# A change to a kernel

A Trainium2 kernel in Tile. Each change is traced through the code before it is run; then its result is given, and at the end why.

## The inputs

From the reference program:

~~~python
D_MODEL = 1024
BATCH = 1
SEQ = 128
DEPTH = 2
DEC_BATCH = 1
DEC_SEQ = 512
PAST_LEN = 128
GRID_W = 64
ROPE_BASE = 10000.0
EPS = 1e-6
Q_BLOCK = 128
CHUNK = 128
D_FF = 4 * D_MODEL
N_MOD = 6
H_A = 4
NOPE_A = 64
ROPE_A = 32
V_A = 64
Q_RANK = 256
KV_RANK = 128
H_B = 4
DH_B = 32
H_C = 8
P_C = 64
N_C = 64
G_C = 2
CONV_K = 5
D_INNER = H_C * P_C
CONV_DIM = D_INNER + 2 * G_C * N_C
SPLIT_SIZES = (Q_RANK, KV_RANK, ROPE_A, H_B * 2 * DH_B, H_B * 2 * DH_B, H_B * 2 * DH_B, D_INNER, CONV_DIM, 2 * H_C)
D_IN_PROJ = sum(SPLIT_SIZES)
MIX_WIDTH = H_A * V_A + H_B * 2 * DH_B + D_INNER
kernel_name = 'hybrid_mla_diff_ssd_flow_step'
~~~

The reference program's inputs, by name, type and shape:

~~~text
x_prompt: float32 [1, 128, 1024]
x_sample: float32 [1, 512, 1024]
cache_mla_ckv: float32 [1, 2, 128, 128]
cache_mla_krope: float32 [1, 2, 128, 32]
cache_diff_k: float32 [1, 2, 128, 4, 64]
cache_diff_v: float32 [1, 2, 128, 4, 64]
state_ssm: float32 [1, 2, 2, 8, 64, 64]
c: float32 [1, 1024]
c_ctx: float32 [1024]
norm1_g: float32 [2, 1024]
norm2_g: float32 [2, 1024]
w_ada: float32 [2, 1024, 6144]
b_ada: float32 [2, 6144]
w_in: float32 [2, 1024, 2480]
w_out: float32 [2, 1024, 1024]
mla_q_norm_g: float32 [2, 256]
mla_kv_norm_g: float32 [2, 128]
w_uq: float32 [2, 256, 384]
w_ukv: float32 [2, 128, 512]
mla_qk_norm_q: float32 [2, 96]
mla_qk_norm_k: float32 [2, 96]
diff_q_norm_g: float32 [2, 32]
diff_k_norm_g: float32 [2, 32]
diff_lq1: float32 [2, 32]
diff_lk1: float32 [2, 32]
diff_lq2: float32 [2, 32]
diff_lk2: float32 [2, 32]
diff_subln_g: float32 [2, 64]
ssm_conv_w: float32 [2, 5, 768]
ssm_conv_b: float32 [2, 768]
ssm_A_log: float32 [2, 2, 8]
ssm_dt_bias: float32 [2, 2, 8]
ssm_D: float32 [2, 8]
ssm_norm_g: float32 [2, 512]
w_ff1: float32 [2, 1024, 4096]
w_ff2: float32 [2, 4096, 1024]
~~~

## The kernel

This version passes the check below. Parts that the changes do not touch are left out, as marked.

~~~python
import contextlib
import math
from contextlib import ExitStack
import numpy as np
import concourse.bass as bass
import concourse.bacc as bacc
import concourse.tile as tile
from concourse import mybir
from concourse.bass_utils import run_bass_kernel_spmd
F32 = mybir.dt.float32
F32R = mybir.dt.float32r
AF = mybir.ActivationFunctionType
ALU = mybir.AluOpType
AX = mybir.AxisListType
PSUM = bass.MemoryType.PSUM
MARK = None
P = 128
D = 1024
KD = D // P
NCTX = 128
NLAT = 512
T = NCTX + NLAT
NT = T // P
HT = T // 2
DEPTH = 2
EPS = 1e-6
D_FF = 4096
GRID_W = 64
H_A, NOPE, ROPE, V_A = 4, 64, 32, 64
QK_A = NOPE + ROPE
H_B, DH = 4, 32
H_C, P_C, N_C, G_C, CONV_K = 8, 64, 64, 2, 5
D_INNER = H_C * P_C
C_CQ, C_CKV, C_KR, C_DQ, C_DK, C_DV, C_Z, C_XBC, C_DT = 0, 256, 384, 416, 672, 928, 1184, 1696, 2464
VEC = {}
ROW = {}
def _table(tab, items):
    off = 0
    for name, n in items:
        tab[name] = (off, n)
        off += n
    return off
NVEC = _table(VEC, [("g1", 8), ("g2", 8), ("bada", 48), ("gq", 2), ("gkv", 1), ("convw", 30), ("convb", 6), ("gsub", 1), ("gssm", 4)])
NROW = _table(ROW, [("qkq", 96), ("qkk", 96), ("dqg", 32), ("dkg", 32), ("lq1", 32), ("lk1", 32), ("lq2", 32),
                    ("lk2", 32), ("alog", 16), ("dtb", 16), ("dd", 8)])
UNIT = {}
def _units():
    items = []
    for nm_ in ("dq", "dk"):
        for hf in range(2):
            items.append((f"{nm_}{hf}", 4 * 256))
    for hf in range(2):
        items.append((f"dv{hf}", 4 * 272))
    for j in range(6):
        items.append((f"xbc{j}", 1024))
    for hf in range(2):
        items.append((f"z0{hf}", 4 * 256))
    for hf in range(2):
        items.append((f"z1{hf}", 4 * 288))
    for j in range(3):
        items.append((f"c{j}", 1024))
    items.append(("wuq", 2 * 384))
    items.append(("wukv", 512))
    for m in range(8):
        items.append((f"wo1_{m}", 6 * 128))
    for h in range(2):
        items.append((f"wo2_{h}", 4 * 2 * 128))
    for q in range(4):
        for m in range(8):
            items.append((f"f1_{q}_{m}", 1024))
        for m in range(8):
            items.append((f"f2_{q}_{m}", 1024))
    return items
NW = _table(UNIT, _units())
SLOT = 1152
GW = T + 2
ADA_T = [(0, 5)] + [(1, j) for j in (1, 0, 2, 3, 4, 5)]
NG, NX, NXS = 44, 7, 8
NWR, NWH, NWL = 2, 3, 2
def build(nc, tc, a, ctx):
    vec, act, pool, pe = nc.vector, nc.scalar, nc.gpsimd, nc.tensor
    cp = ctx.enter_context(tc.tile_pool(name="cp", bufs=1))
    sp = ctx.enter_context(tc.tile_pool(name="sp", bufs=1))
    wp = ctx.enter_context(tc.tile_pool(name="wp", bufs=3))
    psp = ctx.enter_context(tc.tile_pool(name="psp", bufs=1, space=PSUM))
    dp = ctx.enter_context(tc.tile_pool(name="dp", bufs=1, space=bass.MemoryType.DRAM))
    def mark(s):
        if MARK:
            MARK(nc, s)
    @contextlib.contextmanager
    def after(ins):
        with ExitStack() as st_:
            for i_ in ins:
                st_.enter_context(tc.issue_after(i_.ins))
            yield
    def ahead(n):
        return tc.high_priority(offset=n) if n else contextlib.nullcontext()
    uid = [0]
    def nm(s):
        uid[0] += 1
        return f"{s}_{uid[0]}"
    def size(shape):
        n = 1
        for s in shape[1:]:
            n *= s
        return n
    def G(shape, dt=F32, name="g"):
        assert size(shape) <= GW, shape
        return sp.tile(list(shape), dt, tag="G", name=nm(name), bufs=NG)
    def X(shape, dt=F32, name="t"):
        assert size(shape) <= 648, shape
        return sp.tile(list(shape), dt, tag="X", name=nm(name), bufs=NX)
    def Y(shape, dt=F32, name="t"):
        assert size(shape) <= 512, shape
        return sp.tile(list(shape), dt, tag="Y", name=nm(name), bufs=NXS)
    def S(shape, tag, bufs=2, dt=F32):
        return sp.tile(list(shape), dt, tag=tag, name=nm(tag), bufs=bufs)
    def PA(name="pa"):
        return psp.tile([P, 2, 512], F32, tag="pa", name=nm(name), bufs=2)
    def PB(name="pb"):
        return psp.tile([P, 512], F32, tag="pb", name=nm(name), bufs=3)
    def PF(name="pf"):
        return psp.tile([P, 512], F32, tag="pf", name=nm(name), bufs=1)
    def f(ap):
        return ap.bitcast(F32)
    class Part:
        def __init__(self, gen, n, front=0):
            self.gen, self.n, self.k, self.live, self.front = gen, n, 0, True, front
        def step(self):
            try:
                with ahead(self.front):
                    next(self.gen)
                self.k += 1
            except StopIteration:
                self.live = False
    def weave(need, *more):
        parts = list(need) + list(more)
        while any(p.live for p in need):
            e = min((p for p in parts if p.live), key=lambda p: (p.k + 0.5) / p.n)
            e.step()
    class Lag:
        def __init__(self, n):
            self.n, self.q = n, []
        def add(self, fn):
            self.q.append(fn)
            while len(self.q) > self.n:
                self.q.pop(0)()
        def flush(self):
            while self.q:
                self.q.pop(0)()
                yield
    def skewed(gens):
        live, gens = [], list(gens)
        while gens or live:
            if gens:
                live.append(gens.pop(0))
            for g in list(live):
                if next(g, live) is live:
                    live.remove(g)
                yield
    masksr = cp.tile([P, 5, P], F32R, name="masksr")
    identr = cp.tile([P, P], F32R, name="identr")
    ident, ones = f(identr), f(masksr[:, 4])
    never = cp.tile([P, 2, P], F32R, name="never")
    blk2 = cp.tile([P, 2], F32, name="blk2")
    kinds = cp.tile([P, 13], F32, name="kinds")
    vecs = cp.tile([P, DEPTH, NVEC], F32, name="vecs")
    sc = cp.tile([P, KD, 2], F32, name="sc")
    sct = cp.tile([P, KD, 2], F32, name="sct")
# ... lines 170 to 172 left out
    xsave = dp.tile([P, KD, T], F32, name="xsave")
    def load_x(src, k, q=nc.sync):
        x[k] = G([P, T], name="x")
        q.dma_start(x[k], src[:, k])
    pool.memset(ones, 1.0)
    mhalf = cp.tile([P, 32], F32, name="mhalf")
    pool.memset(mhalf, -0.5)
    M_LF, M_LB, M_SF, M_SB = range(4)
    def V(l, name, i=0, n=1):
        o = VEC[name][0] + i
        return vecs[:, l, o:o + n]
# ... lines 184 to 186 left out
    def rsqrt(v, n):
        r = S([P, n], f"r{n}", 4)
        pool.tensor_tensor(out=r, in0=v, in1=mhalf[:, :n], op=ALU.pow)
        return r
    def raw_weights(l, name):
        off, n = UNIT[name]
        raw = wp.tile([P, SLOT], F32, tag="wr", name=nm("wr"), bufs=NWR)
        nc.sync.dma_start(raw[:, :n], a["W"][l, :, off:off + n])
        return raw
    def split(raws, n, eng=vec):
        hi = wp.tile([P, SLOT], F32R, tag="wh", name=nm("wh"), bufs=NWH)
        lo = wp.tile([P, SLOT], F32R, tag="wl", name=nm("wl"), bufs=NWL)
        w = n // len(raws)
        for i, r in enumerate(raws):
            cs = slice(i * w, (i + 1) * w)
            act.copy(out=hi[:, cs], in_=r[:, :w])
            eng.tensor_tensor(out=lo[:, cs], in0=r[:, :w], in1=f(hi[:, cs]), op=ALU.subtract)
        return hi, lo
    class Weights:
        def __init__(self, l, names, ahead, raws={}):
            self.l, self.names, self.ahead, self.raws, self.made = l, names, ahead, raws, {}
            self.pos = 0
        def __call__(self, name):
            end = min(self.names.index(name) + 1 + self.ahead, len(self.names))
            while self.pos < end:
                n = self.names[self.pos]
                raws = self.raws.get(n) or [raw_weights(self.l, n)]
                self.made[n] = split(raws, UNIT[n][1], pool if n in ON_POOL else vec)
                self.pos += 1
            return self.made[name]
    def evac_split(hi, lo, src):
        act.copy(out=hi, in_=src)
        vec.tensor_tensor(out=lo, in0=src, in1=f(hi), op=ALU.subtract)
    def halves(ps):
        return [(ps[:, h, :HT], slice(h * HT, (h + 1) * HT)) for h in range(2)]
    def fm(outs, hi, lo, xh, xl, ks, first, last):
        for i, k in enumerate(ks):
            wh, wl = hi[:, i * P:(i + 1) * P], lo[:, i * P:(i + 1) * P]
            for w, xx, s, e in ((wh, xh, k == first, False), (wh, xl, False, False), (wl, xh, False, k == last)):
                for o, ts in outs:
                    pe.matmul(o, w, xx[k][:, ts], start=s, stop=e)
    def fm_unit(hi, lo, xh, xl, cut=None):
        ps = PA("fm")
        fm((cut or halves)(ps), hi, lo, xh, xl, range(KD), 0, KD - 1)
        return ps
    PIECES = ((0, 0, 128, 0, 0), (0, 128, 320, 128, 1), (1, 0, 320, 320, 1))
    v2 = lambda t_: t_.rearrange("p (h t) -> p h t", h=2)
    mods = [cp.tile([P, 6, KD, 2], F32, name=f"mod{l}") for l in range(DEPTH)]
    amul = [cp.tile([P, 2, KD, 2], F32, name=f"amul{l}") for l in range(DEPTH)]
    shh = [cp.tile([P, 2, KD, 2], F32R, name=f"shh{l}") for l in range(DEPTH)]
    shl = [cp.tile([P, 2, KD, 2], F32R, name=f"shl{l}") for l in range(DEPTH)]
    def ada_finish(l, j, ps, ms=slice(0, KD)):
        n = ms.stop - ms.start
        b = V(l, "bada", j * 8 + ms.start, n)
        vec.tensor_tensor(out=mods[l][:, j, ms], in0=ps, in1=b.unsqueeze(2).to_broadcast([P, n, 2]), op=ALU.add)
        if j in (1, 4):
            g = V(l, "g1" if j == 1 else "g2", ms.start, n)
            vec.scalar_tensor_tensor(out=amul[l][:, j // 4, ms], in0=mods[l][:, j, ms], scalar=1.0,
                                     in1=g.unsqueeze(2).to_broadcast([P, n, 2]), op0=ALU.add, op1=ALU.mult)
        if j in (0, 3):
            evac_split(shh[l][:, j // 3, ms], shl[l][:, j // 3, ms], mods[l][:, j, ms])
    sch = cp.tile([P, KD, 4], F32R, name="sch")
    scz = cp.tile([P, KD, 4], F32R, name="scz")
# ... lines 250 to 253 left out
    class AdaPE:
        def __init__(self, l, j, on_pool):
            self.l, self.j, self.n, self.raws, self.on_pool = l, j, 0, [], on_pool
        def fetch(self):
            h = len(self.raws) // KD
            for k in range(KD):
                self.raws.append(G([P, 512], name="war"))
                c = self.j * 1024 + h * 512
                nc.sync.dma_start(self.raws[-1], a["w_ada"][k * P:(k + 1) * P, c:c + 512])
        def step(self, n=1):
            for _ in range(n):
                if self.n == 2 * KD:
                    return
                h, k = divmod(self.n, KD)
                if k == 0:
                    self.ps = PB("adap")
                raw = self.raws[self.n]
                hi, lo = Y([P, 512], F32R, name="wah"), Y([P, 512], F32R, name="wal")
                act.copy(out=hi, in_=raw)
                (pool if self.n in self.on_pool else vec).tensor_tensor(out=lo, in0=raw, in1=f(hi), op=ALU.subtract)
                pe.matmul(self.ps[:4], sch[:, k, :], hi, start=(k == 0), stop=False)
                pe.matmul(self.ps[:4], scz[:, k, :], lo, start=False, stop=(k == KD - 1))
                self.n += 1
                if k == KD - 1:
                    self.half(h)
        def half(self, h):
            pt = PB("adat")
            row = X([4, 512], name="adarow")
            act.copy(out=row, in_=self.ps[:4])
            for m in range(4):
                pe.transpose(pt[:, 4 * m:4 * m + 4], row[:, m * P:(m + 1) * P], ident[:4, :4])
            p4 = pt[:, :16].rearrange("p (m q v) -> p m q v", q=2, v=2)
            sm = S([P, 4, 2], "adah", 2)
            act.copy(out=sm, in_=p4[:, :, 1])
            vec.tensor_tensor(out=sm, in0=p4[:, :, 0], in1=sm, op=ALU.add)
            ada_finish(self.l, self.j, sm, slice(4 * h, 4 * h + 4))
    def ada_dve(l, j):
        def fetch(i):
            qr, k2 = divmod(i, 4)
            raw = Y([P, 2, 256], name="wa")
            nc.sync.dma_start(raw, a["w_ada"][k2 * 256:(k2 + 1) * 256, j * 1024 + qr * 256:j * 1024 + (qr + 1) * 256]
                              .rearrange("(k p) c -> p k c", p=P))
            return raw
        pt = S([P, 8, 2], "adapt", 2)
        raws = [fetch(0), fetch(1)]
        def columns(qr, acc):
            pp = PB("adad")
            for m in range(2):
                for v in range(2):
                    c = 2 * m + v
                    pe.matmul(pp[:, c:c + 1], acc[:, v, m * P:(m + 1) * P], ones[:, 0:1], start=True, stop=True)
            act.copy(out=pt[:, qr * 2:qr * 2 + 2], in_=pp[:, :4].rearrange("p (m v) -> p m v", v=2))
# ... lines 306 to 333 left out
        yield
    def ada_all(items):
        for l, j in items:
            for _ in ada_dve(l, j):
                mark("fill")
                yield
                mark("fill")
    def ada_rows(items):
        mark("fill")
        row = [[Y([P, 512], name="crow") for _ in range(2)] for _ in range(2)]
# ... lines 344 to 351 left out
        def fetch(i):
            l, j, m, h = units[i]
            raw = Y([P, 512], name="wa")
            nc.sync.dma_start(raw, a["w_adaT"][ADA_T.index((l, j)), m, :, h * 512:(h + 1) * 512])
            return raw
# ... lines 357 to 378 left out
    class Norm:
        def __init__(self, early=True):
            self.zh, self.zl, self.early = [], [], early
        def square(self, k, eng=pool):
            sq = X([P, T], name="nsq")
            if self.early:
                act.activation(out=sq, in_=x[k], func=AF.Square)
            else:
                pool.tensor_tensor(out=sq, in0=x[k], in1=x[k], op=ALU.mult)
            if k == 0:
                self.acc = sq
            else:
                eng.tensor_tensor(out=self.acc, in0=self.acc, in1=sq, op=ALU.add)
# ... lines 392 to 404 left out
        def rows(self):
            pss = PB("nss")
            for t in range(NT):
                ts = slice(t * P, (t + 1) * P)
                pe.matmul(pss[:, t:t + 1], self.acc[:, ts], ones[:, 0:1], start=True, stop=True)
            v = S([P, NT], "v5", 2)
            vec.tensor_scalar(out=v, in0=pss[:, :NT], scalar1=1.0 / D, scalar2=EPS, op0=ALU.mult, op1=ALU.add)
            self.r = rsqrt(v, NT)
        def spread(self):
            R = S([P, T], "nR", 1)
            for t0, t1 in ((0, 4), (4, 5)):
                pr = PB("nrb")
                for t in range(t0, t1):
                    o = (t - t0) * P
                    pe.matmul(pr[:, o:o + P], self.r[:, t:t + 1].to_broadcast([P, P]), ident, start=True, stop=True)
                act.copy(out=R[:, t0 * P:t1 * P], in_=pr[:, :(t1 - t0) * P])
            self.R = R
        def out(self, ps):
            fl = ps.rearrange("p h t -> p (h t)")
            t_ = (X if self.early else G)([P, T], name="un")
            vec.tensor_tensor(out=v2(t_), in0=fl[:, 2:1022].rearrange("p (h t) -> p h t", h=2)[:, :, :HT],
                              in1=v2(self.R), op=ALU.mult)
            if not self.early:
                return t_, None
            b = S([P, 2], "bsh", 3)
            act.copy(out=b, in_=ps[:, 0, 0:2])
            return t_, b
    def residual(l, j, m, ps, hs=(0, 1)):
        for h, c0, c1, t0, v in PIECES:
            if h in hs:
                n = c1 - c0
                src = ps[:, h, c0:c1] if len(hs) == 2 else ps[:, c0:c1]
                vec.scalar_tensor_tensor(out=x[m][:, t0:t0 + n], in0=src, scalar=mods[l][:, j, m, v:v + 1],
                                         in1=x[m][:, t0:t0 + n], op0=ALU.mult, op1=ALU.add)
    def zhalves(ps, c=0):
        return [(ps[:, 0, c:HT + 2], slice(c, HT + 2)), (ps[:, 1, :HT], slice(HT + 2, T + 2))]
    def first_units(W, names, nrm, then=None, late=None):
        ps = [PA("fm") for _ in names]
# ... lines 443 to 457 left out
    def load_rows(l):
        rows = S([P, NROW], "rows", 1)
        nc.sync.dma_start(rows, a["rows"][l])
        return rows
    def mixing(l, nrm, fill, late=None, raws={}):
        scA, scB = QK_A ** -0.5, DH ** -0.5
        W = Weights(l, ["xbc0", "xbc1", "xbc2", "xbc3", "dv0", "dv1", "xbc4", "xbc5"] + ORDER, 0 if late else 1, raws)
        rows = load_rows(l) if l else rows0
        def R(name, i=0, n=None):
            o, m = ROW[name]
            return rows[:, o + i:o + i + (m if n is None else n)]
# ... lines 469 to 474 left out
        def padded(ps, z=None):
# ... lines 476 to 500 left out
            def finish():
                mark(f"{l}xbc")
                th = X([P, 648], name="cth")
                act.activation(out=th[:, :644], in_=cv[:, :644], func=AF.Tanh)
                so = G([P, T], name="xs")
                for o, c, n in ((0, 0, NCTX), (NCTX, NCTX + 4, NLAT)):
                    vec.scalar_tensor_tensor(out=so[:, o:o + n], in0=th[:, c:c + n], scalar=1.0, in1=cv[:, c:c + n],
                                             op0=ALU.add, op1=ALU.mult)
                xs[j] = so
# ... lines 510 to 529 left out
        W.ahead = 1
# ... lines 531 to 538 left out
        ps = [PA("fm") for _ in range(2)]
# ... lines 540 to 579 left out
        def tables(gname, off, tag):
            tcg = S([P, NT, 32], tag + "c", 1)
            tsg = S([P, NT, 32], tag + "s", 1)
            g = R(gname, off, 32)
            pool.tensor_tensor(out=tcg, in0=ropec, in1=g.unsqueeze(1).to_broadcast([P, NT, 32]), op=ALU.mult)
            for hv in range(2):
                for pr_ in range(2):
                    d0, s0 = 16 * hv + 8 * pr_, 16 * hv + 8 * (1 - pr_)
                    pool.tensor_tensor(out=tsg[:, :, d0:d0 + 8], in0=ropes[:, :, d0:d0 + 8],
                                       in1=g[:, s0:s0 + 8].unsqueeze(1).to_broadcast([P, NT, 8]), op=ALU.mult)
            return tcg, tsg
# ... lines 591 to 607 left out
        TP = ((0, 1), (2, 3), (4,))
# ... lines 609 to 682 left out
        for _ in parts:
# ... lines 684 to 736 left out
                        def later(h=h, i=i, key=key, n=n, box=box):
                            mark(lab)
                            pt = PB("stkT")
                            for m in range(2):
                                for t in range(n):
                                    c = (2 * m + t) * P
                                    pe.matmul(pt[:96, c:c + P], box[:, t, m], identr, start=True, stop=True)
                            st_ = G([96, 2, 2, P], F32R, name="stk")
                            act.copy(out=st_[:, :, :n], in_=pt[:96].rearrange("p (m t c) -> p m t c", m=2, t=2)[:, :, :n])
                            stacks[h, key, i] = st_
# ... lines 747 to 783 left out
        def projections():
            for what in PORDER:
                if what == "z":
                    yield from gate(0, ["z00", "z01"], 256)
                    yield from gate(1, ["z10", "z11"], 288)
                elif what == "dq":
                    yield from dqk(["dq0", "dq1"], tq, qB, False)
                elif what == "dk":
                    yield from dqk(["dk0", "dk1"], tk, kB, True)
                else:
                    yield from lowrank()
        mCh, mCl = [], []
        def ssd():
            lab = f"{l}ssd"
            mark(lab)
            NB = NT * 16
# ... lines 800 to 827 left out
            def transposed(c):
                ptx = PB("xT")
                for j in range(4):
                    pe.transpose(ptx[:, j * P:(j + 1) * P], xs[j][:, chunk(c)], ident)
                xtm[c] = G([P, 512], name="xtm")
                act.copy(out=xtm[c], in_=ptx)
                ptb = PB("bT")
                pe.transpose(ptb[:, :P], bT[:, chunk(c)], ident)
                bps[c] = Y([P, P], name="bp")
                act.copy(out=bps[c], in_=ptb[:, :P])
# ... lines 838 to 903 left out
            def weighted(c):
                xw = []
                for g in range(2):
                    xw.append(Y([P, 2, 4, 64], name="xw"))
                    for d in range(2):
                        pool.tensor_tensor(out=xw[g][:, d], in0=xtm[c][:, g * 256:(g + 1) * 256].rearrange("p (h q) -> p h q", h=4),
                                           in1=wst[:, c, d * 8 + g * 4:d * 8 + g * 4 + 4].unsqueeze(2).to_broadcast([P, 4, 64]),
                                           op=ALU.mult)
                return xw
            def states(c, xw):
                mark(lab)
                pst = PB("st")
                for g in range(2):
                    gs = slice(g * 64, g * 64 + 64)
                    pe.matmul(pst[gs], bps[c][:, gs], xw[g].rearrange("p d h q -> p (d h q)"), start=True, stop=True)
                st[c] = G([P, 512], name="st")
                act.copy(out=st[c], in_=pst)
# ... lines 921 to 952 left out
            def begin(c):
                mark(lab)
                cbm[c] = Y([P, 2, P], name="cbm")
                for g in range(2):
                    gs = slice(g * 64, g * 64 + 64)
                    pcb = PB("cb")
                    pe.matmul(pcb[:, :P], bT[gs, chunk(c)], cT[gs, chunk(c)], start=True, stop=True)
                    act.copy(out=cbm[c][:, g], in_=pcb[:, :P])
# ... lines 961 to 976 left out
            def diag(c, g):
                mark(lab)
                if g == 0:
                    py[c] = PF("yd")
                for h in range(4):
                    os_ = slice((g * 4 + h) * 64, (g * 4 + h) * 64 + 64)
                    pe.matmul(py[c][:, os_], eg[c, g][:, h], xtm[c][:, os_], start=True, stop=True)
# ... lines 984 to 1005 left out
            def gated(c):
                mark(lab)
                y = ys[c]
                sq = X([P, 512], name="ysq")
                ss = S([P, 1], "yss", 2)
                act.activation(out=sq, in_=y, func=AF.Square, accum_out=ss)
                vv = S([P, 1], "yvv", 2)
                vec.tensor_scalar(out=vv, in0=ss, scalar1=1.0 / D_INNER, scalar2=EPS, op0=ALU.mult, op1=ALU.add)
                r = rsqrt(vv, 1)
                act.activation(out=y, in_=y, func=AF.Copy, scale=r)
# ... lines 1016 to 1042 left out
            mCl.extend(G([P, T], F32R, name="mCl") for _ in range(4))
            def out(pt, j, src, ts):
                g_ = V(l, "gssm", j)
                act.activation(out=mCh[j][:, ts], in_=src, func=AF.Copy, scale=g_)
                vec.scalar_tensor_tensor(out=mCl[j][:, ts], in0=src, scalar=g_, in1=f(mCh[j][:, ts]),
                                         op0=ALU.mult, op1=ALU.subtract)
# ... lines 1049 to 1064 left out
        def qk_finish(xn, t, gname, tabs, out):
            g = R(gname, 0, NOPE)
            vec.tensor_tensor(out=out[:, :, :NOPE], in0=xn[:, :, :NOPE],
                              in1=g.unsqueeze(1).to_broadcast([P, 4, NOPE]), op=ALU.mult)
            tmp = X([P, 4, 32], name="ropetmp")
            rope_add(out[:, :, NOPE:], xn[:, :, NOPE:], tabs, t, 4, tmp)
# ... lines 1071 to 1171 left out
        KT = [2, 3, 4, 5, 1]
        def softmax(ps_view, ov, two, su):
            nb = S([P, 1], "nb", 4)
            with ahead(A_MAX):
                vec.tensor_reduce(out=nb, in_=ps_view, axis=AX.XY if two else AX.X, op=ALU.max, negate=True)
            with ahead(A_EXP):
                act.activation(out=ov, in_=ps_view, func=AF.Exp, bias=nb, accum_out=su)
        def pv(probs, vt, h, evac, lab):
            pc_ = [None] * 5
            for i in range(6):
                mark(lab)
                if i < 5:
                    pt_ = PB("pT")
                    with ahead(A_PT):
                        for q in range(4):
                            pe.transpose(pt_[:, q * P:(q + 1) * P], probs[q][:, i * P:(i + 1) * P], ident)
                        pc_[i] = Y([P, 512], name="pT")
                        act.copy(out=pc_[i], in_=pt_)
                if i:
                    if i == 1:
                        po = PB("po")
                    kt = KT[i - 1]
                    for q in range(4):
                        pe.matmul(po[:, q * 64:(q + 1) * 64], pc_[i - 1][:, q * P:(q + 1) * P],
                                  vt[kt // 2][:, kt % 2, h],
                                  start=(i == 1 and q == 0), stop=(i == 5 and q == 3))
                if i == 5:
                    evac(po[:, :256].rearrange("p (t d) -> p t d", d=64))
                yield
        def pv_ctx(probs, vt, evac, lab):
            mark(lab)
            pt_ = PB("pTc")
            for h in range(4):
                pe.transpose(pt_[:, h * P:(h + 1) * P], probs[h], ident)
            pc_ = Y([P, 512], name="pT")
            act.copy(out=pc_, in_=pt_)
            yield
            mark(lab)
            po = PB("poc")
            for h in range(4):
                pe.matmul(po[:, h * 64:(h + 1) * 64], pc_[:, h * P:(h + 1) * P], vt[0][:, 0, h],
                          start=True, stop=True)
            evac(po[:, :256].rearrange("p (h d) -> p h d", d=64))
            yield
        def turned(o, j, scale=None):
            mixh[j], mixl[j] = G([P, T], F32R, name="mixh"), G([P, T], F32R, name="mixl")
            for t0, t1 in ((0, 4), (4, 5)):
                pt_ = PB("oT")
                for t in range(t0, t1):
                    pe.transpose(pt_[:, (t - t0) * P:(t - t0 + 1) * P], o[:, t], ident)
                ts = slice(t0 * P, t1 * P)
                src = pt_[:, :(t1 - t0) * P]
                if scale is None:
                    evac_split(mixh[j][:, ts], mixl[j][:, ts], src)
                else:
                    act.activation(out=mixh[j][:, ts], in_=src, func=AF.Copy, scale=scale)
                    vec.scalar_tensor_tensor(out=mixl[j][:, ts], in0=src, scalar=scale, in1=f(mixh[j][:, ts]),
                                             op0=ALU.mult, op1=ALU.subtract)
        def attention(scores_ctx, scores, make_pv_ctx, make_pv, lab, close=None):
            live = []
            def pvstep(n):
                while n and live:
                    try:
                        next(live[0])
                        n -= 1
                    except StopIteration:
                        live.pop(0)
            fins = []
            def finish(n):
                for _ in range(n):
                    fins.pop(0)()
            cprobs = []
            prev = None
            for h in range(4):
                probs = []
                for qi in range(4):
                    mark(lab)
                    n = len(fins)
                    pr, fin_ = scores(h, qi + 1)
                    fins.append(fin_)
                    probs.append(pr)
                    finish(n)
                    if qi == 0 and prev is not None:
                        live.append(make_pv(h - 1, prev))
                        pvstep(1 if len(live) > 1 else 0)
                    else:
                        pvstep(PVS[qi])
                    if qi == 1:
                        mark(lab)
                        if h == 0:
                            cpr = Y([P, 4, P], name="cprob")
                        fins.append(scores_ctx(h, cpr[:, h]))
                        cprobs.append(cpr[:, h])
                    yield
                prev = probs
            finish(len(fins))
            live.append(make_pv_ctx(cprobs))
            pvstep(2)
            if close:
                live.append(close(0))
            live.append(make_pv(3, prev))
            if close:
                live.append(close(1))
            while live:
                pvstep(1)
                yield
        mixh, mixl = {}, {}
        su0 = S([P, NT, H_B], "su0", 1)
        def diff_combine(pr0, pr1, t, h, su1):
            s0 = su0[:, t, h:h + 1]
            r = S([P, 1], "rs2", 4)
            with ahead(A_CMB):
                vec.reciprocal(out=r, in_=su1)
                vec.scalar_tensor_tensor(out=r, in0=r, scalar=nlam, in1=s0, op0=ALU.mult, op1=ALU.mult)
                vec.tensor_scalar(out=pr1, in0=pr1, scalar1=r, scalar2=None, op0=ALU.mult)
                pool.tensor_tensor(out=pr0, in0=pr0, in1=pr1, op=ALU.add)
        oB = []
        def att_b():
            lab = f"{l}attB"
            oB.extend(G([P, NT, P], name="oB") for _ in range(2))
            def pair(o):
                return o.rearrange("p t (h d) -> p t h d", d=64)
            def need(h):
                while (h, 0, 2) not in stacks:
                    p_stack.step()
            def maps(h, t, ps2, pr):
                su1 = S([P, 1], "su2", 4)
                for m in range(2):
                    softmax(ps2[m], pr[m], False, su1 if m else su0[:, t, h:h + 1])
                return lambda: diff_combine(pr[0], pr[1], t, h, su1)
            def scores_ctx(h, out):
                ps = PA("scBc")
                for m in range(2):
                    pe.matmul(ps[:, m, :P], stacks[h, 0, 0][:, m, 0], stacks[h, 1, 0][:, m, 0], start=True, stop=True)
                return maps(h, 0, [ps[:, m, :P] for m in range(2)], [out, X([P, P], name="cprob1")])
            def scores(h, q):
# ... lines 1308 to 1310 left out
                for m in range(2):
                    ps = PA("scB").rearrange("p h t -> p (h t)")
                    w = stacks[h, 0, q // 2][:, m, q % 2]
                    for c, k_ in ((0, stacks[h, 1, 1][:, m]), (256, stacks[h, 1, 2][:, m]), (512, stacks[h, 1, 0][:, m, 1:2])):
                        k_ = k_.rearrange("p t c -> p (t c)")
                        with ahead(A_SCB):
                            pe.matmul(ps[:, c:c + k_.shape[-1]], w, k_, start=True, stop=True)
                    ps2.append(ps[:, :T])
                return pr[0], maps(h, q, ps2, pr)
            def ev_ctx(po):
                for j in range(2):
                    act.copy(out=pair(oB[j])[:, 0], in_=po[:, 2 * j:2 * j + 2])
            def ev(h):
                return lambda po: act.copy(out=pair(oB[h // 2])[:, 1:, h % 2], in_=po)
            yield from attention(scores_ctx, scores, lambda pr: pv_ctx(pr, vB, ev_ctx, lab),
                                 lambda h, pr: pv(pr, vB, h, ev(h), lab), lab)
        def sub_norm(pr_):
# ... lines 1328 to 1346 left out
            yield
        def att_a():
            lab = f"{l}attA"
            mark(lab)
            oA = [G([P, NT, 2, 64], name="oA") for _ in range(2)]
            suA = S([P, NT, H_A], "suA", 1)
            def scores_ctx(h, out):
                ps = PB("scAc")
                pe.matmul(ps[:, :P], qA[0][:, h], kA[0][:, h], start=True, stop=True)
                softmax(ps[:, :P], out, False, suA[:, 0, h:h + 1])
                return lambda: None
            def scores(h, q):
                p_ = G([P, T], name="prob")
                ps = PA("scA").rearrange("p h t -> p (h t)")
                for i, kt in enumerate(KT):
                    with ahead(A_SCA):
                        pe.matmul(ps[:, i * P:(i + 1) * P], qA[q][:, h], kA[kt][:, h], start=True, stop=True)
                softmax(ps[:, :T], p_, False, suA[:, q, h:h + 1])
                return p_, lambda: None
            def ev_ctx(po):
                r = S([P, 4], "rsA", 4)
                vec.reciprocal(out=r, in_=suA[:, 0])
                for j in range(2):
                    hs = slice(2 * j, 2 * j + 2)
                    vec.tensor_tensor(out=oA[j][:, 0], in0=po[:, hs], in1=r[:, hs].unsqueeze(2).to_broadcast([P, 2, 64]),
                                      op=ALU.mult)
            def ev(h):
                def go(po):
                    r = S([P, 4], "rsA", 4)
                    vec.reciprocal(out=r, in_=suA[:, 1:, h])
                    vec.tensor_tensor(out=oA[h // 2][:, 1:, h % 2], in0=po, in1=r.unsqueeze(2).to_broadcast([P, 4, 64]),
                                      op=ALU.mult)
                return go
            def close(j):
                mark(lab)
                turned(oA[j].rearrange("p t h d -> p t (h d)"), j)
                yield
            yield from attention(scores_ctx, scores, lambda pr: pv_ctx(pr, vA, ev_ctx, lab),
                                 lambda h, pr: pv(pr, vA, h, ev(h), lab), lab, close)
        def wo1():
            lab = f"{l}wo"
            xsrc = a["xT"] if l == 0 else xsave
            load_x(xsrc, 0)
            for m in range(KD):
                if m + 1 < KD:
                    load_x(xsrc, m + 1)
                for hf in range(2):
                    mark(lab)
                    hi, lo = W(f"wo1_{m}")
                    ps = PF("wo1")
                    ts = slice(hf * HT, (hf + 1) * HT)
                    fm([(ps[:, :HT], ts)], hi, lo, [None] * 2 + [mixh[2], mixh[3]] + mCh, [None] * 2 + [mixl[2], mixl[3]] + mCl,
                       range(2, 8), 2, 7)
                    residual(l, 2, m, ps, (hf,))
                    yield
        def pace(n):
            fill.k, fill.n = 0, n
        pace(FILL[0])
        ps_ssd, ps_proj = Part(ssd(), N_SSD, A_SSD), Part(projections(), N_PROJ)
        weave([ps_proj], ps_ssd, fill)
        p_b, p_pa = Part(att_b(), N_ATTB, A_ATTB), Part(prep_a(), N_PREP, A_PREP)
        ps_ssd.k, ps_ssd.n = 0, N_TAIL
        p_stack = Part(stack(), N_STACK, A_STACK)
        while (0, 0, 2) not in stacks:
            p_stack.step()
        pace(FILL[1])
        weave([p_b, p_pa, ps_ssd], p_stack, fill)
        p_s = Part(sub_all(sub_norm), N_SUB, A_SUB)
        p_a, p_w = Part(att_a(), N_ATTA, A_ATTA), Part(wo1(), N_WO1)
        pace(FILL[2])
        weave([p_s], p_a, fill)
        weave([p_a, p_w], fill)
        while fill.live:
            fill.step()
        nrm2 = Norm()
        for h in range(2):
            for mi in range(4):
                mark(f"{l}wo")
                m = 4 * h + mi
                hi, lo = W(f"wo2_{h}")
                ps = PA("wo2")
                fm(halves(ps), hi[:, 2 * mi * P:], lo[:, 2 * mi * P:], [mixh[0], mixh[1]], [mixl[0], mixl[1]], range(2), 0, 1)
                residual(l, 2, m, ps)
                mark(f"{l}norm2")
                nrm2.scaled(l, 1, m)
                nrm2.square(m)
        return nrm2
    def sub_all(sub_norm):
        gens = [sub_norm(0), sub_norm(1)]
        for i in range(3):
            for g in gens:
                next(g)
                yield
    N_TAIL = 16
    FF0 = (1, 1, 1, 1, 1, 1, 1, 1)
    FF1 = (1, 0, 1, 0, 1, 0, 1, 0)
    FF2 = range(8)
    AP1, AP0 = (1, 4), ()
    FILL = (.01, 9, 18)
    ROWS_POOL = (1, 2)
    ADA_DVE = ((1, 4, 7), (1, 4, 7))
    CONV_POOL = ()
    ON_POOL = {f"xbc{j}" for j in range(2, 6)} | {"dv0", "dv1"}
    LATE = (0, 0, 0, 0, 2, 4, 5, 5)
    N_STACK = 48
    N_SSD = 34
    N_PROJ = 28
    N_ATTB = 24
    N_PREP = 56
    N_ATTA = 24
    N_WO1 = 16
    N_SUB = 28
    A_MAX = 0
    A_EXP = 0
    A_SCB = 0
    A_SCA = 0
    A_PT = 0
    A_CMB = 0
    A_ATTB = 0
    A_PREP = 0
    A_STACK = 0
    A_ATTA = 0
    A_SUB = 0
    A_SSD = 0
    PVS = (1, 2, 1, 2)
    PORDER = ("dq", "c", "dk", "z")
    names_of = {"z": ["z00", "z01", "z10", "z11"], "dq": ["dq0", "dq1"], "dk": ["dk0", "dk1"], "c": ["c0", "c1", "c2"]}
    ORDER = [n for w in PORDER for n in names_of[w]] + [f"wo1_{m}" for m in range(8)] + ["wo2_0", "wo2_1"]
    def feed_forward(l, nrm, fill):
        names = []
        for q in range(4):
            names += [f"f1_{q}_{m}" for m in range(8)] + [f"f2_{q}_{m}" for m in range(8)]
        W = Weights(l, names, 1)
        nxt = Norm()
        mark(f"{l}ff")
        ready = first_units(W, names[:2], nrm)
        for q in range(4):
            uh, ul = [], []
            for m in range(8):
                mark(f"{l}ff")
                ps = ready.pop(0) if ready else fm_unit(*W(f"f1_{q}_{m}"), nrm.zh, nrm.zl, zhalves)
                t_, b = nrm.out(ps)
                rl = X([P, T], name="relu")
                act.activation(out=rl[:, :NCTX], in_=t_[:, :NCTX], func=AF.Relu, bias=b[:, 0:1])
                act.activation(out=rl[:, NCTX:], in_=t_[:, NCTX:], func=AF.Relu, bias=b[:, 1:2])
                u = X([P, T], name="u2")
                vec.tensor_tensor(out=u, in0=rl, in1=rl, op=ALU.mult)
                h_, l_ = G([P, T], F32R, name="uh"), G([P, T], F32R, name="ul")
                evac_split(h_, l_, u)
                uh.append(h_)
                ul.append(l_)
                for _ in range(FF0[m] if q == 0 else FF1[m]):
                    fill.step()
            for m in range(8):
                mark(f"{l}ff")
                ps = fm_unit(*W(f"f2_{q}_{m}"), uh, ul)
                residual(l, 5, m, ps)
                if q == 3:
                    nc.sync.dma_start(a["yT"][:, m] if l == DEPTH - 1 else xsave[:, m], x[m])
                    if l + 1 < DEPTH:
                        mark(f"{l + 1}norm1")
                        nxt.scaled(l + 1, 0, m)
                        nxt.square(m)
                if m in FF2:
                    fill.step()
        while fill.live:
            fill.step()
        return nxt
    mark("start")
# ... lines 1516 to 1519 left out
    for h in range(2):
        first.fetch()
        for n_ in ("xbc0", "xbc1") if h == 0 else ():
            for i in range(2):
                raws0[n_].append(G([P, 512], name="wr0"))
                o = UNIT[n_][0] + i * 512
                nc.sync.dma_start(raws0[n_][i], a["W"][0, :, o:o + 512])
        for k in range(4 * h, 4 * h + 4):
            load_x(a["xT"], k)
        if h == 0:
            rows0 = load_rows(0)
    mk = X([P, 4, P], name="masks")
    nc.sync.dma_start(mk, a["masks"])
    nc.sync.dma_start(blk2, a["blk2"])
    nc.sync.dma_start(kinds, a["kinds"])
    raws0.update({n_: [raw_weights(0, n_)] for n_ in ("xbc2", "xbc3")})
    second.fetch()
    second.fetch()
    nrm = Norm(False)
    act.copy(out=identr, in_=id_)
    first.step(8)
    for k in range(4):
        nrm.scaled(0, 0, k)
        if k == 1:
            last = nrm.last
    with after(last):
        for k in range(4):
            first.step(2)
            nrm.square(k, vec)
    for k in range(4, 8):
# ... lines 1550 to 1556 left out
    for l in range(DEPTH):
        f0 = Part(ada_all([(0, 2), (0, 3), (0, 4)]) if l == 0 else iter(()), 1)
        n2 = mixing(l, nrm, f0, *((second, raws0) if l == 0 else ()))
        f1 = Part(ada_rows(ADA_T) if l == 0 else iter(()), 57)
        nrm = feed_forward(l, n2, f1)
def _pack(w_in, w_uq, w_ukv, w_out, w_ff1, w_ff2):
    def km(w):
        return w.reshape(w.shape[0] // P, P, w.shape[1]).transpose(1, 0, 2)
    out = np.empty((DEPTH, P, NW), np.float32)
    for l in range(DEPTH):
        def put(name, arr):
            o, n = UNIT[name]
            out[l, :, o:o + n] = arr.reshape(P, n)
        wi = km(w_in[l])
        for hf in range(2):
            ks = slice(4 * hf, 4 * hf + 4)
            put(f"dv{hf}", np.concatenate([wi[:, ks, C_DV:C_DV + 256], wi[:, ks, C_DT:C_DT + 16]], axis=2))
            put(f"dq{hf}", wi[:, ks, C_DQ:C_DQ + 256])
            put(f"dk{hf}", wi[:, ks, C_DK:C_DK + 256])
            put(f"z0{hf}", wi[:, ks, C_Z:C_Z + 256])
            put(f"z1{hf}", np.concatenate([wi[:, ks, C_Z + 256:C_Z + 512], wi[:, ks, C_KR:C_KR + 32]], axis=2))
        for j in range(6):
            put(f"xbc{j}", wi[:, :, C_XBC + j * P:C_XBC + (j + 1) * P])
        for j in range(3):
            put(f"c{j}", wi[:, :, C_CQ + j * P:C_CQ + (j + 1) * P])
        put("wuq", km(w_uq[l]))
        put("wukv", w_ukv[l])
        wo = km(w_out[l])
        f1 = km(w_ff1[l])
        f2 = km(w_ff2[l])
        for m in range(8):
            put(f"wo1_{m}", wo[:, 2:8, m * P:(m + 1) * P])
        for h in range(2):
            put(f"wo2_{h}", wo[:, 0:2, h * 512:(h + 1) * 512].reshape(P, 2, 4, P).transpose(0, 2, 1, 3))
        for q in range(4):
            for m in range(8):
                put(f"f1_{q}_{m}", f1[:, :, (q * 8 + m) * P:(q * 8 + m + 1) * P])
                put(f"f2_{q}_{m}", f2[:, q * 8:q * 8 + 8, m * P:(m + 1) * P])
    return out
def _shape_consts():
    t = np.arange(P)
    masks = np.stack([t[:, None] <= t[None, :], t[:, None] >= t[None, :], t[:, None] > t[None, :], t[:, None] < t[None, :]],
                     axis=1).astype(np.float32)
    half = ROPE // 2
    freqs = 10000.0 ** (-np.arange(0, half, 2, dtype=np.float64) / half)
    n = np.arange(NLAT)
    ar = (n // GRID_W)[:, None] * freqs
    ac = (n % GRID_W)[:, None] * freqs
    c = np.ones((T, 32))
    s = np.zeros((T, 32))
    c[NCTX:] = np.concatenate([np.cos(ar), np.cos(ar), np.cos(ac), np.cos(ac)], axis=1)
    s[NCTX:] = np.concatenate([-np.sin(ar), np.sin(ar), -np.sin(ac), np.sin(ac)], axis=1)
    lay = lambda x: np.ascontiguousarray(x.astype(np.float32).reshape(NT, P, 32).transpose(1, 0, 2))
    blk2 = np.stack([t < 64, t >= 64], axis=1).astype(np.float32)
    kd, hd = (t // 8) % 4, t % 8
    kinds = np.concatenate([(kd % 2 == 0)[:, None], (kd % 2 == 1)[:, None], (kd < 2)[:, None], (kd >= 2)[:, None],
                            -1.0 * (kd >= 2)[:, None], hd[:, None] == np.arange(8)[None, :]], axis=1).astype(np.float32)
    return dict(kinds=kinds, ident=np.eye(P, dtype=np.float32), masks=masks, ropec=lay(c), ropes=lay(s), blk2=blk2)
def host_inputs(i):
    c_ = np.ascontiguousarray
    fm = lambda v: v.reshape(DEPTH, -1, P).transpose(0, 2, 1)
    arr = {}
    x = np.concatenate([i["x_prompt"][0], i["x_sample"][0]], axis=0)
    arr["xT"] = c_(x.reshape(T, KD, P).transpose(2, 1, 0))
    cc = np.stack([i["c_ctx"], i["c"][0]], axis=0)
    arr["cT"] = c_(cc.reshape(2, KD, P).transpose(2, 1, 0))
    ad = i["w_ada"].reshape(DEPTH, D, 6, KD, P)
    arr["w_ada"] = c_(i["w_ada"][0, :, :5 * D])
    arr["w_adaT"] = c_(np.stack([ad[l, :, j].transpose(1, 2, 0) for l, j in ADA_T]))
    arr["W"] = _pack(i["w_in"], i["w_uq"], i["w_ukv"], i["w_out"], i["w_ff1"], i["w_ff2"])
    cw = i["ssm_conv_w"].reshape(DEPTH, CONV_K, 6, P).transpose(0, 3, 2, 1).reshape(DEPTH, P, 30)
    gsub = np.concatenate([i["diff_subln_g"]] * 2, axis=1)[:, :, None]
    arr["vecs"] = c_(np.concatenate([fm(i["norm1_g"]), fm(i["norm2_g"]), fm(i["b_ada"]), fm(i["mla_q_norm_g"]),
                                     fm(i["mla_kv_norm_g"]), cw, fm(i["ssm_conv_b"]), gsub, fm(i["ssm_norm_g"])], axis=2))
    row = np.concatenate([i["mla_qk_norm_q"], i["mla_qk_norm_k"], i["diff_q_norm_g"], i["diff_k_norm_g"],
                          i["diff_lq1"], i["diff_lk1"], i["diff_lq2"], i["diff_lk2"],
                          i["ssm_A_log"].reshape(DEPTH, 16), i["ssm_dt_bias"].reshape(DEPTH, 16), i["ssm_D"]], axis=1)
    arr["rows"] = c_(np.broadcast_to(row[:, None, :], (DEPTH, P, NROW)))
    arr["cdk"] = c_(i["cache_diff_k"][0].reshape(DEPTH, P, 256))
    arr["cdv"] = c_(i["cache_diff_v"][0].reshape(DEPTH, P, 256))
    arr["ckr"] = c_(i["cache_mla_krope"][0])
    arr["cckvT"] = c_(i["cache_mla_ckv"][0].transpose(0, 2, 1))
    st = i["state_ssm"][0].reshape(DEPTH, 2, 2, 4, P_C, N_C)
    arr["h0"] = c_(st.transpose(0, 2, 5, 1, 3, 4).reshape(DEPTH, P, 512))
    arr.update(_shape_consts())
    return arr
OUTS = {"yT": (P, KD, T), "o_ckv": (DEPTH, P, P), "o_kr": (DEPTH, P, 32), "o_dk": (DEPTH, P, 256),
        "o_dv": (DEPTH, P, 256), "o_st": (DEPTH, P, 512)}
def host_outputs(r):
    y = r["yT"].transpose(2, 1, 0).reshape(T, D)
    st = r["o_st"].reshape(DEPTH, 2, N_C, 2, 4, P_C).transpose(0, 3, 1, 4, 5, 2).reshape(1, DEPTH, 2, H_C, P_C, N_C)
    c_ = np.ascontiguousarray
    return (c_(y[None, :NCTX]), c_(y[None, NCTX:]), c_(r["o_ckv"][None]), c_(r["o_kr"][None]),
            c_(r["o_dk"].reshape(1, DEPTH, P, H_B, 2 * DH)), c_(r["o_dv"].reshape(1, DEPTH, P, H_B, 2 * DH)), c_(st))
def program(arrays):
    nc = bacc.Bacc("TRN2", target_bir_lowering=False, num_devices=1)
    a = {}
    for name, x in arrays.items():
        a[name] = nc.dram_tensor(f"in_{name}", x.shape, mybir.dt.from_np(x.dtype), kind="ExternalInput").ap()
    for name, shape in OUTS.items():
        a[name] = nc.dram_tensor(f"out_{name}", shape, F32, kind="ExternalOutput").ap()
    with tile.TileContext(nc, schedule_with_timeline_sim=True) as tc, ExitStack() as ctx:
        build(nc, tc, a, ctx)
    return nc
def kernel(**inputs):
    arrays = host_inputs({k: np.asarray(v) for k, v in inputs.items()})
    nc = program(arrays)
    r = run_bass_kernel_spmd(nc, [{f"in_{k}": v for k, v in arrays.items()}], core_ids=[0])
    return host_outputs({k: r.results[0][f"out_{k}"] for k in OUTS})
~~~

## The check

Each version is built for the chip and then run in the instruction-level simulator with its race detector on. The run must end, and the outputs must be finite and agree with the reference within bounds. A version can fail by a data race, a semaphore race, a deadlock, NaN or inf, wrong values, a read of memory that it has not written, or a refusal by the build. The simulator fills memory that was never written with NaN and refuses most reads of bytes that still belong to an earlier tile. Tile gives a tile its slot at its first write; tiles of one tag take their slots in the order in which the code first writes them, while other ready work may be reordered; a deadlock over slots is found when the kernel is built.

## Change 1, to the kernel above

~~~diff
--- before.py
+++ after.py
@@ -61,10 +61,11 @@
         items.append((f"c{j}", 1024))
     items.append(("wuq", 2 * 384))
     items.append(("wukv", 512))
-    for m in range(8):
-        items.append((f"wo1_{m}", 6 * 128))
-    for h in range(2):
-        items.append((f"wo2_{h}", 4 * 2 * 128))
+    for m in range(4):
+        items.append((f"woc_{m}", 2 * 4 * 128))
+    for n in ("wob", "wo2"):
+        for h in range(2):
+            items.append((f"{n}_{h}", 4 * 2 * 128))
     for q in range(4):
         for m in range(8):
             items.append((f"f1_{q}_{m}", 1024))
@@ -1383,21 +1384,22 @@
                 yield
             yield from attention(scores_ctx, scores, lambda pr: pv_ctx(pr, vA, ev_ctx, lab),
                                  lambda h, pr: pv(pr, vA, h, ev(h), lab), lab, close)
-        def wo1():
+        def wo_part(name, per, ks, xh, xl, src, store):
             lab = f"{l}wo"
-            xsrc = a["xT"] if l == 0 else xsave
-            load_x(xsrc, 0)
+            mark(lab)
+            load_x(src, 0)
             for m in range(KD):
                 if m + 1 < KD:
-                    load_x(xsrc, m + 1)
+                    load_x(src, m + 1)
                 for hf in range(2):
                     mark(lab)
-                    hi, lo = W(f"wo1_{m}")
+                    hi, lo = W(f"{name}_{m // per}")
+                    c = (m % per) * len(ks) * P
                     ps = PF("wo1")
-                    ts = slice(hf * HT, (hf + 1) * HT)
-                    fm([(ps[:, :HT], ts)], hi, lo, [None] * 2 + [mixh[2], mixh[3]] + mCh, [None] * 2 + [mixl[2], mixl[3]] + mCl,
-                       range(2, 8), 2, 7)
+                    fm([(ps[:, :HT], slice(hf * HT, (hf + 1) * HT))], hi[:, c:], lo[:, c:], xh, xl, ks, ks[0], ks[-1])
                     residual(l, 2, m, ps, (hf,))
+                    if hf and store:
+                        nc.sync.dma_start(xsave[:, m], x[m])
                     yield
         def pace(n):
             fill.k, fill.n = 0, n
@@ -1410,9 +1412,13 @@
         while (0, 0, 2) not in stacks:
             p_stack.step()
         pace(FILL[1])
-        weave([p_b, p_pa, ps_ssd], p_stack, fill)
+        weave([ps_ssd], p_b, p_pa, p_stack, fill)
+        done = p_b.k / p_b.n
+        p_c = Part(wo_part("woc", 2, range(4), mCh, mCl, a["xT"] if l == 0 else xsave, True), N_WOC / (1 - done))
+        p_c.k = done * p_c.n
+        weave([p_b, p_pa, p_c], p_stack, fill)
         p_s = Part(sub_all(sub_norm), N_SUB, A_SUB)
-        p_a, p_w = Part(att_a(), N_ATTA, A_ATTA), Part(wo1(), N_WO1)
+        p_a, p_w = Part(att_a(), N_ATTA, A_ATTA), Part(wo_part("wob", 4, range(2, 4), mixh, mixl, xsave, False), N_WO1)
         pace(FILL[2])
         weave([p_s], p_a, fill)
         weave([p_a, p_w], fill)
@@ -1455,6 +1461,7 @@
     N_PREP = 56
     N_ATTA = 24
     N_WO1 = 16
+    N_WOC = 16
     N_SUB = 28
     A_MAX = 0
     A_EXP = 0
@@ -1471,7 +1478,7 @@
     PVS = (1, 2, 1, 2)
     PORDER = ("dq", "c", "dk", "z")
     names_of = {"z": ["z00", "z01", "z10", "z11"], "dq": ["dq0", "dq1"], "dk": ["dk0", "dk1"], "c": ["c0", "c1", "c2"]}
-    ORDER = [n for w in PORDER for n in names_of[w]] + [f"wo1_{m}" for m in range(8)] + ["wo2_0", "wo2_1"]
+    ORDER = [n for w in PORDER for n in names_of[w]] + [f"woc_{m}" for m in range(4)] + ["wob_0", "wob_1", "wo2_0", "wo2_1"]
     def feed_forward(l, nrm, fill):
         names = []
         for q in range(4):
@@ -1585,9 +1592,11 @@
         f1 = km(w_ff1[l])
         f2 = km(w_ff2[l])
         for m in range(8):
-            put(f"wo1_{m}", wo[:, 2:8, m * P:(m + 1) * P])
+            if m % 2 == 0:
+                put(f"woc_{m // 2}", wo[:, 4:8, m * P:(m + 2) * P].reshape(P, 4, 2, P).transpose(0, 2, 1, 3))
         for h in range(2):
-            put(f"wo2_{h}", wo[:, 0:2, h * 512:(h + 1) * 512].reshape(P, 2, 4, P).transpose(0, 2, 1, 3))
+            for n, k in (("wob", 2), ("wo2", 0)):
+                put(f"{n}_{h}", wo[:, k:k + 2, h * 512:(h + 1) * 512].reshape(P, 2, 4, P).transpose(0, 2, 1, 3))
         for q in range(4):
             for m in range(8):
                 put(f"f1_{q}_{m}", f1[:, :, (q * 8 + m) * P:(q * 8 + m + 1) * P])
~~~

### Trace

1. The hunks, in order.
 - `_units`: eight `wo1_m` units of 768 columns become four `woc_m` of 1024, with `wob_0`, `wob_1` and `wo2_0`, `wo2_1` of 1024 each. `SLOT` is 1152.
 - `wo1` becomes `wo_part(name, per, ks, xh, xl, src, store)`. It uses G tiles for `x`, tag pf, W tiles, `mods[l][:, 2]`, and DMAs into `xsave` when `store` is set.
 - The second weave is split: `ps_ssd` alone is needed first, then a new part `p_c` joins `p_b` and `p_pa`.
 - `p_w` becomes the `wob` pass, which reads `xsave`.
 - `N_WOC = 16`, `ORDER` and `_pack` change to match.

2. Packing. `woc_{m//2}` takes `wo[:, 4:8, m*P:(m+2)*P]`, shape [P,4,256], reshaped to [P,4,2,P] and transposed to [P,2,4,P]. For m=5, `wo_part` calls `W("woc_2")` with c = 1·4·128 = 512, and `fm` takes `hi[:, c + i*P]`, which is k = 4+i for the odd m. That agrees. For `wob`, per=4 and len(ks)=2, so m=7 gives c = 3·256 = 768, and the last slice ends at 1024. That agrees with [P,4,2,P]. The totals match too: 8·768 = 6144 before, 4·1024 + 2·1024 = 6144 now, so `NW` is unchanged.

3. Operands. For woc, `ks = range(4)` indexes `mCh[0..3]`, with first 0 and last 3. For wob, `ks = range(2, 4)` indexes the dicts at `mixh[2]` and `mixh[3]`. The old list was `[None]*2 + [mixh[2], mixh[3]] + mCh`, so k=2,3 and k=4..7 are both covered, and `wo2` still adds k=0,1. Each group writes `ps[:, :320]`, 1280 bytes of one bank. Its first matmul has start set and its last has stop, as the Trainium skill's PSUM page requires of a group. The three partial sums are all scaled by the same `mods` column and added to x, so the algebra holds.

4. Are `mCh` and `mCl` complete when `p_c` starts? `weave([ps_ssd], ...)` returns only when `ps_ssd.live` is False, and `p_c` is created after that. The `ssd` generator that writes them has therefore been emitted whole. This closes.

5. DRAM. In layer 0 `p_c` loads from `a["xT"]`, adds, and stores `xsave[:, m]` once hf=1 has run. `wob` then loads `xsave[:, m]`. In layer 1, for m=0: load slices 0 and 1, residual twice, store slice 0. Slice m is always loaded before it is stored. The skill's DMA page says two DMAs on one queue are not ordered and that the completion semaphore is needed. `xsave` is a `dp.tile`, so its accesses are tracked like those of any other tile and receive that wait. `p_w` is created after the weave that requires `p_c` to end. No race is found.

6. The division `N_WOC / (1 - done)`. `attention` for att_b yields 16 times in the loops. At the tail, pv2 has one step left and takes it along with one step of `pv_ctx`. Then come 1 remaining ctx step, 6 pv steps and one empty step, 8 yields. The total is 24 = `N_ATTB`. `done` could be 1 only if all 24 were taken while `ps_ssd` was live. With r ssd yields left and `ps_ssd.n = 16`, the terminating ssd step is chosen at (r+.5)/16. At r=15 that is .969, and p_b's 24th step stands at 23.5/24 = .979, so `done` = 23/24. Only r=16 or more would reach 1. The body of `ssd` is left out, so r is not known.

7. G slots. The new pass loads x tiles while `stacks` and the probabilities of att_b are alive. Each x tile is stored and replaced by the later `load_x`, so about three are live at once when weights are ready. The compensation is that `mCh` and `mCl`, eight tiles, end before att_a. The sum cannot be formed because `prep_a` and `stack` are partly left out.

8. Weight slots. `W("z11")` prefetches the next name, which was `wo1_0` and is now `woc_0`, so one wl slot of two stays held as before. The first `W("woc_0")` in `p_c` also splits `woc_1`. That may wait for an earlier weight unit still in use. Those uses do not need `woc_1`, and other ready work can move ahead. A cycle would need something more, such as a G shortage. It stays possible but unproved.

9. The other operand of `residual(l, 2, m, ps, (hf,))` is `mods[l][:, 2, m, v:v+1]`. Who writes that in layer 0? `ada_finish(0, 2, ...)` is reached only through `f0 = Part(ada_all([(0, 2), (0, 3), (0, 4)]) ..., 1)`, that is, through `fill`. So emission of `fill` steps must get past item (0, 2) before `p_c`'s first residual. Previously the consumer `wo1` first appeared in `weave([p_a, p_w], fill)`, after the whole second weave and after `weave([p_s], p_a, fill)`.

10. Fill counts by hand. `pace(.01)`: the first fill key is .5/.01 = 50, never the minimum while projections run near 1, so no step is taken. `pace(9)`: keys are .5/9, 1.5/9, ..., 8.5/9 = .944. `ada_dve` fetches 16 blocks per j (`divmod(i, 4)`, four quarters), and its yields are partly left out. `FILL` is 9 then 18 for one plus two items, which suggests nine steps per item. On that reading `mods[0][:, 2]` is produced by the eighth or ninth step, at key .833 or .944.

11. `p_c` starts with k = done·n, so its first key lies just above `done`. Example, r=8: the ssd end is chosen at 8.5/16 = .531, p_b has taken 13 steps (12.5/24 = .521), and `done` = .542. Then n = 16/.458 = 34.9 and k = 18.9, so the first key is .556. Fill has taken 5 steps (4.5/9 = .5), and its next key is .611. The first residual is then emitted before (0, 2) is complete. Example, r=15: `done` = .958, the first key is above .944, and all nine fill steps precede it. The order is safe only when `done` lies near the end, whereas the new part is shaped to use a remaining stretch of att_b.

12. Does anything else order them? `wo_part` contains no loop stepping `fill`, unlike `need(h)`, which steps `p_stack`. Dependencies follow the emitted order, so a read emitted ahead of the write waits for nothing. The `mods0` tile already holds its slot from the j=1 and j=0 writes, and its j=2 columns remain unwritten NaN fill. In layer 1 `ada_rows(ADA_T)` is drained by `while fill.live` in `feed_forward`, so only layer 0 is exposed.

13. Weighing. Packing, indices, PSUM groups and the `xsave` round trip all close. The strongest open fault is the layer 0 read of `mods[0][:, 2]` before the paced ada part writes it, a read of never-written memory. It depends on left-out yield counts, as do the slot deadlock and the division by zero, which are less likely. The forecast is a failure by the unwritten gate columns, with real room for a pass if the ssd tail ends late.

Verdict before the run: it reads memory that it has not written, or goes out of bounds (chance of passing: 42 in 100).

### Result

The version read memory that it had not written, or went out of bounds.

~~~text
RuntimeError: Attempt to read data for sbuf tensor mod0_86 (id: 15) accessed memory that's uninitialized
~~~

## Trying a fix

Step 9 found this fault: mod0_86 in the message is the layer 0 `mods` tile, whose gate columns j=2 come only through paced `fill`. A repair must tie each `residual(l, 2, m, ...)` of `wo_part` to the emission of its column's write.

~~~diff
--- before.py
+++ after.py
@@ -237,8 +237,10 @@
     shh = [cp.tile([P, 2, KD, 2], F32R, name=f"shh{l}") for l in range(DEPTH)]
     shl = [cp.tile([P, 2, KD, 2], F32R, name=f"shl{l}") for l in range(DEPTH)]
+    written = set()
     def ada_finish(l, j, ps, ms=slice(0, KD)):
         n = ms.stop - ms.start
         b = V(l, "bada", j * 8 + ms.start, n)
         vec.tensor_tensor(out=mods[l][:, j, ms], in0=ps, in1=b.unsqueeze(2).to_broadcast([P, n, 2]), op=ALU.add)
+        written.update((l, j, m) for m in range(ms.start, ms.stop))
         if j in (1, 4):
             g = V(l, "g1" if j == 1 else "g2", ms.start, n)
@@ -1390,4 +1392,6 @@
             load_x(src, 0)
             for m in range(KD):
+                while fill.live and (l, 2, m) not in written:
+                    fill.step()
                 if m + 1 < KD:
                     load_x(src, m + 1)
~~~

Before each m, `wo_part` steps `fill` until `ada_finish` has recorded (l, 2, m), so the gate's write precedes its read. In layer 1 `fill` is empty and the guard ends the loop. The failing version was built and had no slot deadlock; the patch only moves some ada steps forward, in a burst over tags such as Y, X and pb. A new slot cycle there, or a later fault hidden until now, is the remaining risk, and a pass is likelier. Chance of passing: 80 in 100.

The patched version passed the check.

The pass confirms that `mods[0][:, 2]` was the only unwritten data the check met; the patched version was not run on a chip. The patch cures the fault: each `residual` now follows the emission of its column's write. It gives up some pacing, since `fill` may run in a burst at the first m. That `ada_dve` reaches `ada_finish` for item (0, 2) rests on left-out lines; the pass agrees with it.

## Why change 1 failed

Tile derives dependencies from emitted order, so a read emitted before its write waits for no later write. Before the change, `wo1` took its first step only after three whole weaves, the third of them run after `pace(FILL[2])`, which left `fill` room for item (0, 2); that was pacing, not an explicit order.

On a chip (not run) each product whose gate column was not yet written would be scaled by whatever bytes SBUF held there and added to x, giving wrong values in x and `xsave`. The harm is real.

The trace in hindsight. Steps 9 to 12 decided it. Step 10's nine steps per item was inferred from `FILL` with `ada_dve` partly left out, and the runs do not test it, because the patched version waits on recorded columns and not on a count. Step 11's r values were examples, since `ssd` is partly left out, but the result shows that a reader came first. The division by zero and the slot cycle did not occur in the patched version, which keeps the same division and the same woc units; its simulator pass says nothing about a chip.

To carry over. When a consumer part is moved earlier in a paced weave, list every operand it reads, including small gate columns, and check that the write of each one is forced to be emitted before its read, not merely paced to be. The producing part need not finish as a whole.
